# A change to a kernel

A Trainium2 kernel in raw Bass. Each change is traced through the code before it is run; then its result is given, and at the end why.

## The inputs

From the reference program:

~~~python
D_MODEL = 1024
BATCH = 1
SEQ = 256
DEPTH = 2
GRID_W = 64
CTX_LEN = 256
N_MIXERS = 3
Q_BLOCK = 128
ROPE_THETA = 10000.0
NORM_EPS = 1e-6
N_MOD = 6
MLA_HEADS = 8
MLA_Q_LORA = 512
MLA_KV_LORA = 256
MLA_NOPE = 128
MLA_ROPE = 64
MLA_V = 128
CONV_WIDTH = 3
CONV_DIM = D_MODEL
GQA_HEADS = 16
GQA_KV_HEADS = 8
GQA_HEAD_DIM = 128
MOE_GROUPS = 4
MOE_EXPERTS_PER_GROUP = 8
MOE_EXPERTS = MOE_GROUPS * MOE_EXPERTS_PER_GROUP
MOE_TOP_K = 2
MOE_FF = 512
MOE_BLOCK = 128
HEAD_DIM = 64
ATTN_Q_HEADS = D_MODEL // (2 * HEAD_DIM)
ATTN_KV_HEADS = max(1, ATTN_Q_HEADS // 4)
RET_HEADS = D_MODEL // (2 * HEAD_DIM)
ATTN_WIDTH = ATTN_Q_HEADS * HEAD_DIM
KV_WIDTH = ATTN_KV_HEADS * HEAD_DIM
RET_WIDTH = RET_HEADS * HEAD_DIM
MIX_WIDTH = ATTN_WIDTH + RET_WIDTH
IN_WIDTH = ATTN_WIDTH + 2 * KV_WIDTH + 4 * RET_WIDTH
WINDOW = 128
ATTN_BLOCK = 128
RET_CHUNK = 128
RET_THETA = 10000.0
D_FF = ((8 * D_MODEL // 3 + 127) // 128) * 128
LN_EPS = 1e-5
GN_EPS = 1e-6
def setup_inputs(seed=0):
    out = dict(first_inputs(seed))
    for name, value in second_inputs(seed + 1).items():
        if name != "x":
            out[name + "_2"] = value
    return out
def setup_inputs(seed=0):
    import zlib
    import numpy as np
    out = dict(_drawn_inputs(seed))
    spreads = {}
    factors = {'mla_g_q': 8.0,
     'mla_g_kv': 6.688,
     'moe_b_group': 12.473,
     'attn_sinks_2': 37.618,
     'norm_ffn_g': 3.768,
     'moe_b_expert': 6.032}
    for name, (base, spread) in spreads.items():
        noise = np.random.default_rng([zlib.crc32(name.encode()), seed]).standard_normal(out[name].shape)
        drawn = base * np.exp(spread * noise) if base else spread * noise
        out[name] = __import__('jax').numpy.asarray(drawn.astype(out[name].dtype))
    for name, factor in factors.items():
        out[name] = (out[name] * factor).astype(out[name].dtype)
    return out
~~~

## The kernel

This version passes the check below. Parts that the changes do not touch are left out, as marked.

~~~python
from contextlib import ExitStack
import concourse.bass as bass
import numpy as np
from concourse import mybir
F32 = mybir.dt.float32
F32R = mybir.dt.float32r
I32 = mybir.dt.int32
BF16 = mybir.dt.bfloat16
ACT = mybir.ActivationFunctionType
ALU = mybir.AluOpType
X = mybir.AxisListType.X
P = 128
# ... lines 13 to 30 left out
D_FF = 2816
FFT = D_FF // P
HD = 64
AH, AKV, RH = 8, 2, 8
ALPHA = (2 * LAYERS) ** 0.25
LN_EPS, GN_EPS = 1e-5, 1e-6
MASKED = -1e30
RING = 6
SLOT = 4096
RING_2 = 4
EXTRA = 4
AHEAD = 4
A_PLACE = RING + EXTRA
SPARE_PLACE = A_PLACE + 1
RING_2_ORDER = (1, 3, 2, 0)
SCRATCH = 256
UNIT = 1024
# ... lines 48 to 54 stand in the diff
    return EXPERTS + 2 * tokens // (CAP + 1) + 2
def shape_constants():
    f = np.float32
    ident = np.eye(P, dtype=f)
    ones = np.ones((P, P), f)
    before = np.triu(np.ones((P, P), f), 1)
    iota = np.tile(np.arange(P, dtype=f), (P, 1))
    lane = np.arange(P)[:, None] + P * np.arange(4)[None, :]
    place = np.concatenate([2 * lane + 1, 2 * lane + 2, lane + 1], axis=1).astype(f)
    half = (np.arange(P)[:, None] // CAP - 2).astype(f)
    base = np.concatenate([ident, ones, before, iota, place, half], axis=1)
    def angles(pos, half, theta):
        freq = theta ** (-np.arange(half, dtype=f) / f(half))
        return (pos.astype(f)[:, None] * freq[None, :].astype(f)).astype(f)
    rows, cols = np.repeat(np.arange(TL // GRID_W), GRID_W), np.tile(np.arange(GRID_W), TL // GRID_W)
    quarter = ROPE // 4
    ang = np.concatenate([angles(p, quarter, f(10000.0)).T for p in (rows, rows, cols, cols)], axis=0)
# ... lines 72 to 93 left out
            turn_r[b + 2 * i, b + 2 * i + 1] = 1.0
    head_mean = np.kron(np.eye(2, dtype=f), np.full((HD, HD), 1.0 / HD, f))
    q, k = np.arange(P)[:, None], np.arange(P)[None, :]
    own = np.where(q >= k, 0.0, MASKED).astype(f)
    prev = np.where(q - k + P < P, 0.0, MASKED).astype(f)
    mask = np.concatenate([own, prev, own], axis=1)
    log_gamma = np.log1p(-np.exp2(-5.0 - np.arange(RH, dtype=f))).astype(f)
    diff = np.arange(TL, dtype=f)[None, :] - np.arange(P, dtype=f)[:, None]
    decay = [np.where(diff >= 0, np.exp(np.maximum(diff, 0.0) * g), 0.0).astype(f) for g in log_gamma]
    mix = np.concatenate([np.cos(a), np.sin(a), np.cos(r), np.sin(r), turn_a, turn_r, head_mean, mask,
                          ones / f(D)] + decay, axis=1).astype(f)
    return base, mla, mix
VEC = {}
VEC_WIDTH = 0
for _name, _width in (("cond", 2 * KD), ("b_mod", 2 * 48), ("norm_mix", 2 * KD), ("norm_ffn", 2 * KD),
                      ("final", KD), ("g_q", 4), ("g_kv", 2), ("conv", 3 * KD), ("ln", LAYERS * 6 * KD),
                      ("router", 2 * KD * 36), ("router_bias", 2 * 36), ("sinks", LAYERS * AH)):
# ... lines 111 to 118 stand in the diff
    made = []
    def __init__(self, sem, base=0, per_turn=0):
        self.sem, self.base, self.n, self.per_turn = sem, base, base, per_turn
        Signal.made.append(self)
class Lane:
    def __init__(self, eng, line, spare):
        self.eng, self.line, self.spare, self.turn, self.last = eng, line, spare, None, None
    def wait(self, signal, value):
        value += signal.base
        if self.turn is not None and signal.per_turn:
            value = self.turn * signal.per_turn + value
        self.eng.wait_ge(signal.sem, value)
    def inc(self, ins, signal=None):
        signal = signal or self.line
        ins.then_inc(signal.sem, 1)
        signal.n += 1
        self.last = (signal, signal.n - signal.base)
# ... lines 136 to 141 left out
def program(nc, xT, vec, base_c, mla_c, mix_c, cond_c, w, out):
    ctx = ExitStack()
    with ctx:
# ... lines 145 to 177 left out
        ps = ctx.enter_context(nc.psum_tensor("ps", [P, 8, 512], F32))
# ... lines 179 to 202 left out
        loop_line = {"act": sig("loop_line_act", ACT_PER_LAYER), "dve": sig("loop_line_dve", DVE_PER_LAYER)}
        loads, frees, arrivals, place_of, before = [], [], [], [], []
# ... lines 205 to 214 left out
        def plan(src, shape, freed_by, at=None):
            n = len(loads)
            if at is None:
# ... lines 218 to 241 left out
        def slot_ready(L, n, later=0):
# ... lines 243 to 245 left out
        def begin(L, name):
            s = counters[name]
            if s:
                value = 3 * s
                if L.turn is not None:
# ... lines 251 to 270 left out
        class Opening:
            SLOTS = 4
            def __init__(self):
# ... lines 274 to 280 left out
                self.var = shared("norm_var", 1)
# ... lines 282 to 322 left out
            def act(self, L):
# ... lines 324 to 335 left out
                L.eng.wait_ge(self.var.sem, 1)
# ... lines 337 to 345 left out
            def dve(self, L):
# ... lines 347 to 353 left out
                L.inc(v.tensor_scalar(RS[:, 0, :], ps[:, 6, :], 1.0 / D, NORM_EPS, ALU.mult, ALU.add), self.var)
# ... lines 355 to 368 left out
        def stream_weights(L, weights, bank, signal, half_in=None):
# ... lines 370 to 420 left out
        WEIGHT_SUMS = SPARE[:, KD * (TL + 4):KD * (TL + 4) + 2 * RAW_UNITS].rearrange("p (u a) -> p u a", a=2)
# ... lines 422 to 424 left out
        def raw_columns(L, gain, bias):
            cols = RAW_HIGH[:, :, TL:TL + 4]
            L.inc(L.eng.tensor_scalar(cols[:, :, 0], gain, -1.0, None, ALU.mult))
            L.inc(L.eng.tensor_scalar(cols[:, :, 2], gain if bias is None else bias, 0.0 if bias is None else 1.0, None, ALU.mult))
# ... lines 429 to 431 left out
            if bias is None:
# ... lines 433 to 441 left out
        def raw_products(L, stage, u, bank):
            L.wait(stage.w_split, u + 1)
            wh, wl = stage.parts(u)
            for k in range(KD):
                if u == 0:
                    L.wait(stage.raw_split, k + 1)
# ... lines 448 to 450 left out
            L.inc(mm, stage.w_used)
        def correct_raw(L, stage, u, bank, o, signal=None):
            stage.units_used(L, u + 1)
# ... lines 454 to 459 left out
        class EarlyLayerNorm:
            FIRST = 4
            def __init__(self, i):
# ... lines 463 to 472 left out
                self.var = shared("norm_var", 1, 3)
# ... lines 474 to 476 left out
                self.raw = raw_stream(3, 1) if i == 2 else raw_stream(1, 1)
# ... lines 478 to 481 left out
            def own_tiles(self, L):
                return () if not self.raw or self.goes_on(L) else (KD - 1,)
# ... lines 484 to 498 left out
            def act_raw(self, L, k):
                if self.raw and self.goes_on(L):
                    L.wait(self.centred, k + 1)
                    keep_raw_high(L, LN_OFF[:, k, :], self.gain(k), k, self.raw)
            def dve_raw(self, L, k):
                if self.raw and self.goes_on(L):
                    keep_raw_low(L, LN_OFF[:, k, :], self.gain(k), k, self.raw)
# ... lines 506 to 511 left out
            def act(self, L):
                load_table(L, ACT.Sqrt)
                self.act_square(L, KD - 1)
                self.act_raw(L, KD - 1)
                L.wait(self.mean, 1)
                L.inc(L.eng.activation(LN_MEAN_SQ, ps[:, 6, 0:TL], ACT.Square), self.kept)
                L.inc(L.eng.copy(LN_MEAN, ps[:, 6, 0:TL]), self.kept)
                L.wait(self.var, 1)
                L.inc(L.eng.activation(RS[:, 0, 0:TL], RS[:, 0, 0:TL], ACT.Sqrt), self.std)
                stage, later = self.next
                on = self.goes_on(L)
                if on:
                    stage.round_weights(L, UNITS - 1, later)
                    if self.raw:
                        stage.round_weights(L, UNITS, later)
                for k in range(KD):
                    L.wait(self.scaled, k + 1)
                    L.inc(L.eng.activation(XT[:, k, 0:TL], XT[:, k, 0:TL], ACT.Identity,
# ... lines 530 to 539 stand in the diff
                    L.join()
                    other = XT[:, 0, 0:TL] if k == 1 else LN_SUM
                    L.inc(L.eng.tensor_tensor(LN_SUM, other, XT[:, k, 0:TL], ALU.add), self.ready if k == self.FIRST - 1 else None)
            def dve_centre(self, L, k):
                L.wait(self.kept, 1)
                L.inc(L.eng.tensor_tensor(LN_OFF[:, k, :], XT[:, k, 0:TL], LN_CENTRE, ALU.subtract), self.centred)
            def dve_sum(self, L, k):
                L.join()
                other = LN_OFF[:, self.FIRST, :] if k == self.FIRST + 1 else LN_SUM
                L.inc(L.eng.tensor_tensor(LN_SUM, other, LN_OFF[:, k, :], ALU.add), self.ready if k == KD - 2 else None)
            def dve_sum_square(self, L, k):
                L.wait(self.squares, k + 1)
                L.join()
                other = LN_SQ[:, 0, :] if k == 1 else LN_SQUARES
                L.inc(L.eng.tensor_tensor(LN_SQUARES, other, LN_SQ[:, k, :], ALU.add), self.ready if k == KD - 2 else None)
            def dve(self, L):
                for k in (KD - 2, KD - 1):
# ... lines 557 to 559 left out
                L.inc(L.eng.scalar_tensor_tensor(out=RS[:, 0, 0:TL], in0=ps[:, 7, 0:TL], scalar=LN_EPS / ALPHA ** 2, in1=LN_MEAN_SQ,
                                                 op0=ALU.add, op1=ALU.subtract), self.var)
                own = self.own_tiles(L)
                for k in own:
                    L.wait(self.kept, 3)
                    L.inc(L.eng.tensor_tensor(LN_OFF[:, k, :], LN_OFF[:, k, :], LN_MEAN, ALU.subtract))
                L.wait(self.std, 1)
                L.inc(L.eng.reciprocal(RS[:, 0, 0:TL], RS[:, 0, 0:TL]))
                L.join()
                stage, later = self.next
                on = self.goes_on(L)
                if self.raw and on:
                    stage.split_weights(L, UNITS - 1, later)
                for k in range(KD):
                    if k not in own:
                        L.wait(self.less_mean, k + 1)
                    L.inc(L.eng.scalar_tensor_tensor(out=XT[:, k, 0:TL], in0=LN_OFF[:, k, :],
                                                     scalar=LNP[:, 2 * self.i * KD + k:2 * self.i * KD + k + 1],
                                                     in1=RS[:, 0, 0:TL], op0=ALU.mult, op1=ALU.mult), self.scaled)
                    if k >= 2 and on:
# ... lines 580 to 590 stand in the diff
                if self.raw and self.goes_on(L):
                    L.wait(self.raw[1], KD)
                for k in range(KD):
                    if k in self.own_tiles(L):
                        continue
                    d = LN_OFF[:, k, :]
                    L.inc(L.eng.tensor_tensor(d, d, LN_MEAN, ALU.subtract), self.less_mean)
        x_high, x_split = sig("x_high"), sig("x_split")
        def stream_split(use, per_turn):
            return [Signal(s.sem, KD * use, 3 * KD * per_turn) for s in (x_high, x_split)]
        def stream_high(L, made, k, signals):
            L.wait(made, k + 1)
            L.inc(L.eng.copy(XS[:, 0, k, :], XT[:, k, 0:TL]), signals[0])
        def stream_low(L, k, signals):
            L.wait(signals[0], k + 1)
            L.inc(L.eng.tensor_tensor(XS[:, 1, k, :], XT[:, k, 0:TL], high(XS[:, 0, k, :]), ALU.subtract), signals[1])
        ROUTER_SHIFT = RS[:, 0, 0:KD * 36].rearrange("p (k n) -> p k n", k=KD)
# ... lines 608 to 610 left out
        class TokenNorm:
            def __init__(self, l):
# ... lines 613 to 616 left out
                self.var = shared("norm_var", 1)
# ... lines 618 to 678 left out
            def act(self, L):
                load_table(L, ACT.Sqrt)
                begin(L, "act")
                L.wait(self.var, 1)
                L.inc(L.eng.activation(TOKEN_ROOT, TOKEN_ROOT, ACT.Sqrt), self.std)
                end(L, "act")
            def dve(self, L):
                begin(L, "dve")
                L.wait(self.sums, 2)
                L.inc(L.eng.tensor_scalar(TOKEN_ROOT, ps[:, 5, 0:4].rearrange("p (t a) -> p t a", a=2)[:, :, 0], 1.0 / D, NORM_EPS,
                                          ALU.mult, ALU.add), self.var)
# ... lines 690 to 694 left out
        class Norm:
            def __init__(self, name, l, which, tokens):
                self.l, self.which, self.T = l, which, tokens
                plain = which == 2
                self.raw = raw_stream(0, 0)
# ... lines 700 to 702 left out
                self.var = shared("norm_var", 1)
# ... lines 704 to 717 left out
            def act_raw(self, L, k):
                keep_raw_high(L, XT[:, k, 0:TL], vcol("final", KD)[:, k:k + 1], k, self.raw)
            def dve_raw(self, L, k):
                keep_raw_low(L, XT[:, k, 0:TL], vcol("final", KD)[:, k:k + 1], k, self.raw)
            BUSY = {2: 4}
            def pe(self, L):
                if self is norms[4]:
                    self.before_sums = 3 * counters["pe"]
                    counters["pe"] += 1
                    return
                begin(L, "pe")
                keep_busy(L, self.BUSY.get(norms.index(self), 0), 7)
                end(L, "pe")
            def act(self, L):
                load_table(L, ACT.Sqrt)
                begin(L, "act")
                T = self.T
                if self is norms[4]:
                    for u in range(2, UNITS + 1):
                        ffns[0].round_weights(L, u)
                L.wait(self.var, 1)
                L.inc(L.eng.activation(RS[:, 0, 0:T], RS[:, 0, 0:T], ACT.Sqrt), self.std)
                if self is norms[2]:
                    for k in range(KD):
                        L.wait(self.scaled, k + 1)
# ... lines 743 to 751 stand in the diff
                T = self.T
                if self is norms[4]:
                    L.inc(L.eng.memset(LN_MEAN, 0.0))
                    for u in range(2, UNITS):
                        ffns[0].split_weights(L, u)
                L.wait(self.sums, 1)
                L.inc(L.eng.tensor_scalar(RS[:, 0, 0:T], ps[:, self.bank, 0:T], 1.0 / D, NORM_EPS, ALU.mult, ALU.add), self.var)
                if self is norms[4]:
                    ffns[0].split_weights(L, UNITS)
                if self is norms[2]:
                    conv.split_weights(L, 1)
                L.wait(self.std, 1)
                L.inc(L.eng.reciprocal(RS[:, 0, 0:T], RS[:, 0, 0:T]))
                L.join()
                for k in range(KD):
                    if self is norms[2]:
                        L.inc(L.eng.scalar_tensor_tensor(out=A[:, k, 0:T], in0=XT[:, k, 0:T], scalar=GAIN[self.l][:, self.which, k, 0:1],
                                                         in1=RS[:, 0, 0:T], op0=ALU.mult, op1=ALU.mult), self.scaled)
                    else:
                        L.inc(L.eng.scalar_tensor_tensor(out=XT[:, k, 0:T], in0=XT[:, k, 0:T],
                                                         scalar=vcol("final", KD)[:, k:k + 1], in1=RS[:, 0, 0:T],
# ... lines 773 to 778 stand in the diff
                        L.inc(L.eng.scalar_tensor_tensor(out=CONV_XS[:, 1, k, :], in0=A[:, k, 0:T], scalar=self.shift(k),
                                                         in1=high(CONV_XS[:, 0, k, :]), op0=ALU.add, op1=ALU.subtract), conv.x_split)
                    conv.split_weights(L, CONV_AHEAD)
# ... lines 782 to 788 stand in the diff
                self.i = i
                self.banks = (2, 3)
                self.split = stream_split(i + 1, 1)
                self.raw = raw_stream(2, 1)
                self.mean_kept = sig("ln1_mean_kept", 1)
                self.mean = shared("ln_mean", 1, 3)
                self.centred = shared("ln_centred", KD, 3)
                self.squares = shared("norm_sq_act", KD, 3)
                self.sums = shared("norm_sums", 1, 3)
                self.var = shared("norm_var", 1, 3)
                self.std = shared("norm_std", 1, 3)
                self.scaled = shared("norm_scaled", KD, 3)
                self.done = shared("norm_done", KD, 3)
            def mean_tile(self, L, added, k, value=None):
                if k == 0:
                    L.eng.wait_ge(mix_in.sem, 32)
                L.wait(added, value or k + 1)
                mm = L.eng.matmul(ps[:, self.banks[0], 0:TL], MEAN, XT[:, k, 0:TL], start=k == 0, stop=k == KD - 1)
                if k == KD - 1:
                    L.inc(mm, self.mean)
            def pe_sums(self, L):
                for k in range(KD):
                    L.wait(self.squares, k + 1)
                    mm = L.eng.matmul(ps[:, self.banks[1], 0:TL], MEAN, LN_TILES[:, k, TL:TA], start=k == 0, stop=k == KD - 1)
                L.inc(mm, self.sums)
            def pe(self, L):
                end(L, "pe")
            def gain(self, k):
                return LNP[:, 2 * self.i * KD + k:2 * self.i * KD + k + 1]
            def act_raw(self, L, k):
                keep_raw_high(L, XT[:, k, 0:TL], self.gain(k), k, self.raw)
            def dve_raw(self, L, k):
                keep_raw_low(L, XT[:, k, 0:TL], self.gain(k), k, self.raw)
            def act(self, L):
                load_table(L, ACT.Sqrt)
                L.wait(self.mean, 1)
                L.inc(L.eng.copy(LN_MEAN, ps[:, self.banks[0], 0:TL]), self.mean_kept)
                for k in range(KD):
# ... lines 827 to 833 stand in the diff
                    L.wait(self.scaled, k + 1)
                    L.inc(L.eng.activation(XT[:, k, 0:TL], XT[:, k, 0:TL], ACT.Identity,
                                           bias=LNP[:, (2 * self.i + 1) * KD + k:(2 * self.i + 1) * KD + k + 1]), self.done)
# ... lines 837 to 854 stand in the diff
                for k in range(KD):
                    L.inc(L.eng.scalar_tensor_tensor(out=XT[:, k, 0:TL], in0=LN_TILES[:, k, 0:TL],
                                                     scalar=LNP[:, 2 * self.i * KD + k:2 * self.i * KD + k + 1],
                                                     in1=RS[:, 0, 0:TL], op0=ALU.mult, op1=ALU.mult), self.scaled)
                    if k >= 2:
# ... lines 860 to 866 stand in the diff
        COND_ROW = take(D)
        COND = take(KD * 32).rearrange("p (k n) -> p k n", k=KD)
        MLAC = take(2 * TL + P)
        SMALL = take(16)
        PTL = [take(4 * P).rearrange("p (k t) -> p k t", k=4) for _ in range(2)]
        CQ = take(4 * TL).rearrange("p (c t) -> p c t", c=4)
        KT = take(HEADS * TA).rearrange("p (h t) -> p h t", h=HEADS)
        V = take(4 * D).rearrange("p (t c) -> p t c", t=4)
        latents_at = take.used()
        CKV = take(2 * TA).rearrange("p (c t) -> p c t", c=2)
        after_latents = take(2 * TA)
        assert latents_at - HEADS * TA - 4 * D <= EXTRA_AT + SLOT
        KPE = take(TA)
        QRAW, T1, QR = (take(TL) for _ in range(3))
        QN = take(2 * TL).rearrange("p (j t) -> p j t", j=2)
        PL = [arena[:, latents_at + i * 2 * TA:latents_at + (i + 1) * 2 * TA].rearrange("p (j n) -> p j n", j=2) for i in range(2)]
        SQ = [after_latents[:, 0:TA], after_latents[:, TA:2 * TA]]
# ... lines 884 to 888 left out
        class Mla:
            PAIRS, UNITS_Q = 4, 8
            def __init__(self, later):
# ... lines 892 to 897 left out
                self.var = shared("norm_vars", 2)
# ... lines 899 to 930 left out
            def pe(self, L):
# ... lines 932 to 962 left out
                L.eng.wait_ge(self.var.sem, 1)
# ... lines 964 to 975 left out
                for t in range(4):
# ... lines 977 to 983 left out
                    if t == 1:
                        L.eng.wait_ge(self.var.sem, 2)
# ... lines 986 to 1082 left out
            def act(self, L):
# ... lines 1084 to 1086 left out
                for i in range(7):
# ... lines 1088 to 1095 left out
                    if i == 4:
                        L.eng.wait_ge(self.var.sem, 1)
                        L.inc(act.activation(RS[:, 0, :], RS[:, 0, :], ACT.Sqrt), self.std)
                for i in range(16):
                    if i == 8:
                        L.eng.wait_ge(self.var.sem, 2)
# ... lines 1102 to 1157 left out
            def dve(self, L):
# ... lines 1159 to 1165 left out
                def normalise_latents(i):
# ... lines 1167 to 1169 left out
                    L.inc(dve.tensor_scalar(rs, ps[:, 5 + i, 0:TL if i else TA], 1.0 / width, NORM_EPS, ALU.mult, ALU.add), self.var)
# ... lines 1171 to 1270 left out
        class Moe:
            def __init__(self, l, tokens, norm, order):
# ... lines 1273 to 1299 left out
                self.hidden = sig(f"moe{l}_hidden")
# ... lines 1301 to 1364 left out
            def pe(self, L):
# ... lines 1366 to 1422 left out
                def expert(turn, a):
# ... lines 1424 to 1427 left out
                    with pe.Fori(lo, hi) as b:
# ... lines 1429 to 1435 left out
                        mm.then_inc(self.hidden.sem, 1)
# ... lines 1437 to 1473 left out
                if self.next_norm is not norms[4]:
# ... lines 1475 to 1481 left out
            def act(self, L):
# ... lines 1483 to 1503 left out
                def expert(turn, a):
                    lo, hi = self.range_of(act, turn, a)
                    with act.Fori(lo, hi) as b:
                        act.wait_ge(self.hidden.sem, b + 1)
# ... lines 1508 to 1516 left out
                if self.next_norm is norms[2]:
                    for i in range(CONV_AHEAD):
                        conv.round_weights(L, i)
                if self.next_norm is norms[4]:
                    for u in range(2):
                        ffns[0].round_weights(L, u)
                for i, k in enumerate(self.ADDED):
                    L.wait(self.x_added, i + 1)
                    if self.next_norm is norms[4]:
# ... lines 1526 to 1528 left out
            def dve(self, L):
# ... lines 1530 to 1690 left out
                if self.next_norm is norms[4]:
                    raw_columns(L, vcol("final", KD), None)
                    ffns[0].split_weights(L, 0)
                for i in range(2):
                    L.wait(self.combined, i + 1)
                    for k in self.ADDED[4 * i:4 * i + 4]:
# ... lines 1697 to 1699 left out
                        if self.next_norm is norms[4] and k >= 2:
                            norms[4].dve_raw(L, k - 2)
                if self.next_norm is norms[2]:
                    conv.split_weights(L, 0)
                if self.next_norm is norms[4]:
                    for k in (KD - 2, KD - 1):
                        norms[4].dve_raw(L, k)
                    ffns[0].split_weights(L, 1)
# ... lines 1708 to 1724 left out
        class Conv:
# ... lines 1726 to 1743 left out
            def round_weights(self, L, i):
                if i % 4 == 0:
                    slot_ready(L, self.slots[i // 4])
                if i >= UNITS:
                    L.eng.wait_ge(self.tiles.sem, i - UNITS + 1)
                L.inc(L.eng.copy(self.parts(i)[0], self.unit(i)), self.w_high)
            def split_weights(self, L, i):
                L.wait(self.w_high, i + 1)
                high_part, low_part = self.parts(i)
                L.inc(L.eng.tensor_tensor(low_part, self.unit(i), high(high_part), ALU.subtract), self.w_split)
# ... lines 1754 to 1801 left out
            def act(self, L):
                act = L.eng
                begin(L, "act")
                for i in range(CONV_AHEAD + 1, UNITS):
                    self.round_weights(L, i)
                for i in range(4 * KD):
# ... lines 1808 to 1815 left out
                    if i + UNITS < 4 * KD:
                        self.round_weights(L, i + UNITS)
# ... lines 1818 to 1883 left out
        retained_at = KD * (TL + 4) + 2 * RAW_UNITS
# ... lines 1885 to 1911 left out
        class Ffn:
            def __init__(self, ln, use, gu, dn):
# ... lines 1914 to 1921 left out
                self.entry = lns[1] if use else None
                self.low_kept = shared("ffn_low_kept", 2 * FFT - RAW_UNITS, 2)
# ... lines 1924 to 1926 left out
                self.hidden = shared("ffn_hidden", FFT, 2)
# ... lines 1928 to 1946 left out
                n = self.first + FFT // 2 + m
                tiles = range(KD * third, min(KD * (third + 1), FFT))
                wv = slot(n)[:, 0:FFT * P].rearrange("p (k n) -> p k n", k=FFT)
                return n, wv[:, tiles.start:tiles.stop, :], tiles
            def parts(self, u):
                count = len(self.unit(u)[2])
                return [WS[:, j, u % UNITS, 0:count * P].rearrange("p (k n) -> p k n", k=count) for j in range(2)]
            def units_used(self, L, count):
                L.wait(self.w_used, count + UNITS)
            def round_weights(self, L, u, later=0):
                n, source, _ = self.unit(u)
                slot_ready(L, n, later)
                self.units_used(L, u + 1 - UNITS + later * SPLITS_PER_LAYER)
                L.inc(L.eng.copy(self.parts(u)[0], source), self.w_high)
            def split_weights(self, L, u, later=0):
                wh, wl = self.parts(u)
# ... lines 1963 to 1969 stand in the diff
                    wh, wl = self.parts(u)
                    tiles = self.unit(u)[2]
                    total = KD if u < 2 * FFT else FFT
                    for i, k in enumerate(tiles):
                        if u == RAW_UNITS:
                            L.wait(self.x_split, k + 1)
                        elif 2 * FFT <= u < 2 * FFT + 3:
                            L.wait(self.h_split, k + 1)
                        if u < FFN_UNITS - 3:
                            L.eng.matmul(ps[:, bank, :].rearrange("p (j t) -> p j t", j=2), wh[:, i, :], moving[:, :, k, :],
                                         start=k == 0, stop=False)
                        else:
                            for j in range(2):
                                L.eng.matmul(ps[:, bank, 0:TL], wh[:, i, :], moving[:, j, k, :], start=k == 0 and j == 0, stop=False)
# ... lines 1984 to 1992 stand in the diff
                    if u == 0 and not self.entry and L.turn == 0:
                        norms[4].pe_sums(L, moes[1].ADDED)
# ... lines 1995 to 2002 stand in the diff
                    if m >= 2:
                        L.wait(self.y_added, m - 1)
                    for third in range(3):
                        products(2 * FFT + 3 * m + third, 4 + m % 2, HS)
                        if m == self.ln.FIRST and third == 1:
                            self.ln.pe_centre(L)
                end(L, "pe")
            def act(self, L):
                act = L.eng
                def round_weights(u):
                    if u < FFN_UNITS:
                        self.round_weights(L, u)
                def round_hidden(f):
                    L.wait(self.hidden, f + 1)
                    L.inc(act.copy(HS[:, 0, f, :], HF[f % 2]), self.h_high)
                def keep_low(u, o, bank, signal):
                    self.units_used(L, u + 1)
# ... lines 2020 to 2032 stand in the diff
                        L.inc(act.activation(SA[f % 2], SA[f % 2], ACT.Silu, bias=WEIGHT_SUMS[:, 2 * f, 1:2]), self.silu)
                    else:
                        L.inc(act.activation(SA[f % 2], SA[f % 2], ACT.Silu), self.silu)
                        L.wait(self.h_split, f - 1)
                        keep_low(2 * f + 1, HF[f % 2], self.bank(2 * f + 1), self.low_kept)
                round_hidden(FFT - 1)
                for m in range(KD):
                    for third in range(3):
                        round_weights(2 * FFT + UNITS + 3 * m + third)
                        if m == self.ln.FIRST and third == 1:
                            self.ln.act_centre(L)
                        if m == KD - 3 and third == 0:
                            for k in range(4):
                                self.ln.act_square(L, k)
                            for k in range(2):
                                self.ln.act_raw(L, k)
# ... lines 2049 to 2057 left out
                stage, later = self.next
                for u in range(UNITS - 1):
                    if self.ln.goes_on(L):
                        stage.round_weights(L, u, later)
                    if u == 0:
                        self.ln.act_square(L, KD - 2)
                        for k in (KD - 3, KD - 2):
                            self.ln.act_raw(L, k)
                end(L, "act")
            def dve(self, L):
                v = L.eng
                def split_weights(u):
                    if u < FFN_UNITS:
                        self.split_weights(L, u)
                def sum_parts(u, o, signal=None):
                    L.wait(self.low_kept, u + 1 - RAW_UNITS)
                    L.inc(v.tensor_tensor(o, o, ps[:, self.bank(u), 0:TL], ALU.add), signal)
                def correct(u, o, signal=None):
                    correct_raw(L, self, u, self.bank(u), o, signal)
                def split_hidden(f):
                    L.wait(self.h_high, f + 1)
                    L.inc(v.tensor_tensor(HS[:, 1, f, :], HF[f % 2], high(HS[:, 0, f, :]), ALU.subtract), self.h_split)
# ... lines 2080 to 2090 stand in the diff
                    L.join()
                    if raw:
                        L.inc(v.scalar_tensor_tensor(out=HF[f % 2], in0=HF[f % 2], scalar=WEIGHT_SUMS[:, 2 * f + 1, 1:2],
                                                     in1=SA[f % 2], op0=ALU.add, op1=ALU.mult), self.hidden)
                    else:
                        L.inc(v.tensor_tensor(HF[f % 2], SA[f % 2], HF[f % 2], ALU.mult), self.hidden)
                split_hidden(FFT - 1)
                stage, later = self.next
                on = self.ln.goes_on(L)
                if self.ln.raw and on:
                    raw_columns(L, LNP[:, 2 * self.ln.i * KD:(2 * self.ln.i + 1) * KD],
                                LNP[:, (2 * self.ln.i + 1) * KD:(2 * self.ln.i + 2) * KD])
                for m in range(KD):
                    for third in range(3):
                        split_weights(2 * FFT + UNITS + 3 * m + third)
                        if m == KD - 3 and third == 0:
                            for k in range(1, 4):
# ... lines 2108 to 2122 left out
                    else:
                        if on:
                            stage.split_weights(L, 0, later)
                        self.ln.dve_sum_square(L, m - 1)
                        if on:
                            stage.split_weights(L, 1, later)
# ... lines 2129 to 2142 left out
                if on:
                    for u in range(2, UNITS - 1):
                        stage.split_weights(L, u, later)
# ... lines 2146 to 2148 left out
        class Mixer:
# ... lines 2150 to 2152 left out
            def __init__(self, ln):
# ... lines 2154 to 2161 left out
                self.raw = shared("rope_raw", 13, 1)
# ... lines 2163 to 2182 left out
                self.var = sig("mix_var", 2)
# ... lines 2184 to 2217 left out
            def round_weights(self, L, u, later=0):
                n, source = self.unit(u)
                slot_ready(L, n, later)
                self.units_used(L, u + 1 - UNITS + later * SPLITS_PER_LAYER)
                L.inc(L.eng.copy(self.parts(u)[0], source), self.w_high)
            def split_weights(self, L, u, later=0):
                high_part, low_part = self.parts(u)
                L.wait(self.w_high, u + 1 + later * SPLITS_PER_LAYER)
                L.inc(L.eng.tensor_tensor(low_part, self.unit(u)[1], high(high_part), ALU.subtract), self.w_split)
# ... lines 2227 to 2246 left out
            def pe(self, L):
                pe = L.eng
                def products(u, out_ap, x_ready=None):
                    L.wait(self.w_split, u + 1)
                    high_part, low_part = self.parts(u)
                    for k in range(KD):
                        if x_ready:
                            L.wait(x_ready, k + 1)
                        for weights, x in ((high_part, 0), (high_part, 1), (low_part, 0)):
                            mm = pe.matmul(out_ap, weights[:, k, :], XS[:, x, k, :], start=k == 0 and x == 0 and weights is high_part,
                                           stop=k == KD - 1 and weights is low_part)
                    L.inc(mm, self.w_used)
                def project(i):
                    if i >= 2:
                        L.wait(self.raw, i - 1)
# ... lines 2262 to 2270 left out
                def turn(i):
                    L.wait(self.raw, i + 1)
# ... lines 2273 to 2282 left out
                def retention_values(q):
# ... lines 2284 to 2288 left out
                    for t in range(2):
                        for i in range(2):
                            k = 2 * q + i
                            for weights, x in ((high_part, 0), (high_part, 1), (low_part, 0)):
                                mm = pe.matmul(ps[:, 5 + t, :], XS[:, x, k, t * P:(t + 1) * P], weights[:, i, :],
                                               start=k == 0 and x == 0 and weights is high_part,
                                               stop=k == KD - 1 and weights is low_part)
# ... lines 2296 to 2332 left out
                L.wait(lns[0].var, 1)
# ... lines 2334 to 2390 left out
                def y_products(m, k, last=False):
# ... lines 2392 to 2394 left out
                    for weights, x in ((high_part, 0), (high_part, 1), (low_part, 0)):
                        mm = pe.matmul(self.y_tile(m), weights[:, k - first, cols], YS[:, k, x, :],
                                       start=m % 2 == 0 and k == 0 and x == 0 and weights is high_part,
                                       stop=m % 2 == 1 and k == KD - 1 and weights is low_part)
# ... lines 2399 to 2451 left out
            def act(self, L):
                act = L.eng
                begin(L, "act")
                def keep_raw(i):
                    part, u = self.ROTATED[i][0], self.unit_of(i)
                    if u is None:
# ... lines 2458 to 2463 left out
                    L.inc(act.activation(RAW[i % 2], self.tile(i), ACT.Copy, scale=scale), self.raw)
                    if u is not None:
                        self.round_weights(L, u + UNITS)
# ... lines 2467 to 2481 left out
                for i in range(self.STEPS):
                    if i < self.VALUE_STEP:
                        keep_raw(i)
                    elif i < self.STEPS - 1:
                        self.round_weights(L, VALUE_UNIT + UNITS + i - self.VALUE_STEP)
                    if i == 0:
                        for u in (RAW_GATES + 2, RAW_GATES + 3):
                            self.round_weights(L, u)
# ... lines 2490 to 2508 left out
                def root(half):
                    L.wait(self.var, half + 1)
# ... lines 2511 to 2514 left out
                self.round_weights(L, Y_UNIT + 3)
# ... lines 2516 to 2524 left out
                self.round_weights(L, B_UNIT)
                square(1)
                self.round_weights(L, B_UNIT + 1)
                root(1)
                self.round_weights(L, B_UNIT + 2)
                round_gated(0)
                self.round_weights(L, B_UNIT + 3)
                round_gated(1)
                for i in range(4):
                    ffns[1].round_weights(L, i)
# ... lines 2535 to 2538 left out
            def dve(self, L):
# ... lines 2540 to 2542 left out
                def rotate(i):
                    part, t = self.ROTATED[i]
                    cos, sin = (COS_A, SIN_A) if i < 5 else (COS_R, SIN_R)
                    L.wait(self.raw, i + 1)
# ... lines 2547 to 2632 left out
                def variance(half):
# ... lines 2634 to 2636 left out
                    L.inc(v.tensor_scalar(ROOTS[:, half, :], ROOTS[:, half, :], 1.0 / HD, GN_EPS, ALU.mult, ALU.add), self.var)
# ... lines 2638 to 2674 left out
                for i in range(4):
# ... lines 2676 to 2679 left out
                    if i < 2:
                        ffns[1].split_weights(L, i)
# ... lines 2682 to 2686 left out
        later = LaterMods()
# ... lines 2688 to 2696 left out
        ffns = [Ffn(lns[0], 0, "ffn1_w_gu_2", "ffn1_w_down_2")]
        mixer = Mixer(lns[1])
        ffns.append(Ffn(lns[2], 1, "ffn2_w_gu_2", "ffn2_w_down_2"))
        ffns[0].next = lns[0].next = (mixer, 0)
        lns[1].next = (ffns[1], 0)
        ffns[1].next = lns[2].next = (ffns[0], 1)
        for l in range(LAYERS):
            before_layer = [s.n for s in slot_in]
            ffns[0].plan(l)
            mixer.plan(l)
            ffns[1].plan(l)
# ... lines 2708 to 2711 left out
        layer = [ffns[0], lns[0], mixer, lns[1], ffns[1], lns[2]]
# ... lines 2713 to 2715 left out
        def _(sp):
# ... lines 2717 to 2719 left out
            def load(n):
                if before[n] is not None and frees[before[n]][1]:
# ... lines 2722 to 2730 left out
            while n < len(loads):
                moe = next((m for m in moes if m.first == n), None)
                if moe is None:
# ... lines 2734 to 2736 left out
                for n in range(moe.first, moe.first + 3 * AHEAD):
                    if place_of[n] == late[2] and moe is moes[1]:
                        sp.wait_ge(conv.tiles.sem, conv.y_first)
                    if place_of[n] == late[0]:
                        if moe is moes[0]:
# ... lines 2742 to 2751 left out
                def load_expert(turn, a):
                    e = turn * AHEAD + a
                    blocks = blocks_through(e)
                    sp.wait_ge(moe.hidden.sem, blocks)
# ... lines 2756 to 2807 left out
        def _(pe):
            L = Lane(pe, line["pe"], spare)
            pe.sem_inc(ffns[0].w_used.sem, UNITS)
# ... lines 2811 to 2820 left out
        def _(dve):
# ... lines 2822 to 2829 left out
            for l in range(LAYERS):
# ... lines 2831 to 2839 left out
                assert loop_line["dve"].n == (DVE_PER_LAYER, DVE_LAST)[l], (l, loop_line["dve"].n)
# ... lines 2841 to 2897 left out
~~~

## The check

Each version is built for the chip and then run in the instruction-level simulator with its race detector on. The run must end, and the outputs must be finite and agree with the reference within bounds. A version can fail by a data race, a semaphore race, a deadlock, NaN or inf, wrong values, a read of memory that it has not written, or a refusal by the build. The simulator fills memory that was never written with NaN and refuses most reads of bytes that still belong to an earlier tile. The race detector takes semaphore waits and drains, with what follows from them, as order. Queue order serves between TensorE's matmuls and transposes, except in the row-tile case below; on another engine it does not order a compute instruction's write after an earlier compute instruction's read, whatever the distance. It also counts as data races, when nothing orders them, two engines on one PSUM bank and 32-partition quadrant, reads included; two matmuls from different row tiles of one tiling mode into one bank and quadrant; and two Pool instructions in which different Q7 cores both read or both write the same 16 partitions, the cores being counted from each operand's start partition. A wait on an engine's compute instruction covers its earlier compute instructions. Most reads of SBUF or PSUM bytes last written under another tensor's name are refused, padding included.

## Change 1, to the kernel above

~~~diff
--- before.py
+++ after.py
@@ -48,7 +48,7 @@
 UNITS = (RING - RING_2) * SLOT // (2 * UNIT)
 MIXER_UNITS = 4 * 5 + KD
 CONV_AHEAD = 2
-RAW_UNITS = 4
+RAW_UNITS = 6
 FFN_UNITS = 2 * FFT + KD * 3
 FIRST_BYTE = SCRATCH + 256
 def blocks_of(tokens):
@@ -111,8 +111,8 @@
     VEC[_name] = VEC_WIDTH
     VEC_WIDTH += _width
 ACT_PER_LAYER = 7
-DVE_PER_LAYER = 172
-DVE_LAST = 169
+DVE_PER_LAYER = 180
+DVE_LAST = 177
 SPLITS_PER_LAYER = 2 * FFN_UNITS + MIXER_UNITS
 assert SPLITS_PER_LAYER % UNITS == 0
 class Signal:
@@ -530,10 +530,12 @@
                                            bias=LNP[:, (2 * self.i + 1) * KD + k:(2 * self.i + 1) * KD + k + 1]), self.done)
                     if k and on:
                         stream_high(L, self.done, k - 1, self.split)
+                    if k == 3 and on and stage is ffns[0]:
+                        stage.round_weights(L, UNITS + 1, later)
                 if on:
                     stream_high(L, self.done, KD - 1, self.split)
-                    if self.raw:
-                        stage.round_weights(L, UNITS + 1, later)
+                    for u in (2, 3) if stage is ffns[0] else (1,):
+                        stage.round_weights(L, UNITS + u, later)
                 end(L, "act")
             def dve_first(self, L, k):
                 if k:
@@ -580,11 +582,13 @@
                         stream_low(L, k - 2, self.split)
                     if k == 3 and on and self.raw:
                         stage.split_weights(L, UNITS, later)
+                    if k == 6 and on and stage is ffns[0]:
+                        stage.split_weights(L, UNITS + 1, later)
                 if on:
                     for k in (KD - 2, KD - 1):
                         stream_low(L, k, self.split)
-                if on:
-                    stage.split_weights(L, UNITS + 1, later)
+                    for u in (2, 3) if stage is ffns[0] else (1,):
+                        stage.split_weights(L, UNITS + u, later)
                 end(L, "dve")
             def pool(self, L):
                 L.wait(self.kept, 3)
@@ -743,9 +747,11 @@
                         L.inc(L.eng.activation(CONV_XS[:, 0, k, :], A[:, k, 0:T], ACT.Identity, bias=self.shift(k)), conv.x_high)
                     conv.round_weights(L, CONV_AHEAD)
                 else:
+                    ffns[0].round_weights(L, UNITS + 1)
                     for k in range(KD):
                         stream_high(L, self.scaled, k, self.split)
-                    ffns[0].round_weights(L, UNITS + 1)
+                    for u in (UNITS + 2, UNITS + 3):
+                        ffns[0].round_weights(L, u)
                 end(L, "act")
             def dve(self, L):
                 begin(L, "dve")
@@ -773,6 +779,8 @@
                                                          op0=ALU.mult, op1=ALU.mult), self.scaled)
                         if k >= 2:
                             stream_low(L, k - 2, self.split)
+                        if k == 4:
+                            ffns[0].split_weights(L, UNITS + 1)
                 if self is norms[2]:
                     for k in range(KD):
                         L.eng.wait_ge(conv.x_high.sem, k + 1)
@@ -782,7 +790,8 @@
                 if self.which == 2:
                     for k in (KD - 2, KD - 1):
                         stream_low(L, k, self.split)
-                    ffns[0].split_weights(L, UNITS + 1)
+                    for u in (UNITS + 2, UNITS + 3):
+                        ffns[0].split_weights(L, u)
                 end(L, "dve")
         class LayerNorm:
             def __init__(self, i):
@@ -827,7 +836,8 @@
                     L.wait(self.centred, k + 1)
                     L.inc(L.eng.activation(LN_TILES[:, k, TL:TA], LN_TILES[:, k, 0:TL], ACT.Square), self.squares)
                 stage, later = self.next
-                stage.round_weights(L, UNITS, later)
+                for u in (UNITS, UNITS + 1):
+                    stage.round_weights(L, u, later)
                 L.wait(self.var, 1)
                 L.inc(L.eng.activation(RS[:, 0, 0:TL], RS[:, 0, 0:TL], ACT.Sqrt), self.std)
                 for k in range(KD):
@@ -837,18 +847,19 @@
                     if k:
                         stream_high(L, self.done, k - 1, self.split)
                 stream_high(L, self.done, KD - 1, self.split)
-                stage.round_weights(L, UNITS + 1, later)
+                for u in (UNITS + 2, UNITS + 3):
+                    stage.round_weights(L, u, later)
                 end(L, "act")
             def dve(self, L):
                 L.wait(self.mean_kept, 1)
                 for k in range(KD):
                     L.inc(L.eng.tensor_tensor(LN_TILES[:, k, 0:TL], XT[:, k, 0:TL], LN_MEAN, ALU.subtract), self.centred)
                 stage, later = self.next
-                stage.split_weights(L, UNITS - 2, later)
-                stage.split_weights(L, UNITS - 1, later)
+                for u in (UNITS - 2, UNITS - 1, UNITS):
+                    stage.split_weights(L, u, later)
                 L.wait(self.sums, 1)
                 L.inc(L.eng.tensor_scalar(RS[:, 0, 0:TL], ps[:, self.banks[1], 0:TL], LN_EPS / ALPHA ** 2, None, ALU.add), self.var)
-                stage.split_weights(L, UNITS, later)
+                stage.split_weights(L, UNITS + 1, later)
                 L.wait(self.std, 1)
                 L.inc(L.eng.reciprocal(RS[:, 0, 0:TL], RS[:, 0, 0:TL]))
                 L.join()
@@ -860,7 +871,8 @@
                         stream_low(L, k - 2, self.split)
                 for k in (KD - 2, KD - 1):
                     stream_low(L, k, self.split)
-                stage.split_weights(L, UNITS + 1, later)
+                for u in (UNITS + 2, UNITS + 3):
+                    stage.split_weights(L, u, later)
                 end(L, "dve")
         take = carver()
         take(2 * TL)
@@ -1963,7 +1975,7 @@
                 L.wait(self.w_high, u + 1 + later * SPLITS_PER_LAYER)
                 L.inc(L.eng.tensor_tensor(wl, self.unit(u)[1], high(wh), ALU.subtract), self.w_split)
             def bank(self, u):
-                return 2 * (u // 2 % 3) + u % 2
+                return 2 * ((u // 2 + (2 if self.entry else 0)) % 4) + u % 2
             def pe(self, L):
                 def products(u, bank, moving):
                     L.wait(self.w_split, u + 1)
@@ -1984,9 +1996,6 @@
                         mm = L.eng.matmul(ps[:, bank, 0:TL], wl[:, i, :], moving[:, 0, k, :], start=False, stop=k == total - 1)
                     L.inc(mm, self.w_used)
                 for u in range(RAW_UNITS):
-                    if u == 2 and self.entry:
-                        L.wait(self.entry.var, 1)
-                        L.wait(self.entry.mean_kept, 1)
                     raw_products(L, self, u, self.bank(u))
                     if u == 0 and self.entry:
                         self.entry.pe_sums(L)
@@ -1995,8 +2004,11 @@
                         L.eng.wait_ge(stages_done.sem, norms[4].before_sums)
                         L.eng.sem_inc(stages_done.sem, 1)
                 for u in range(RAW_UNITS, 2 * FFT):
-                    if u >= 6:
-                        L.wait(self.hidden, u // 2 - 2)
+                    if u == RAW_UNITS and self.entry:
+                        L.wait(self.entry.var, 1)
+                        L.wait(self.entry.mean_kept, 1)
+                    if u >= 8:
+                        L.wait(self.hidden, u // 2 - 3)
                     products(u, self.bank(u), XS)
                 L.wait(self.hidden, FFT - 1)
                 for m in range(KD):
@@ -2020,13 +2032,14 @@
                     L.inc(act.copy(o, ps[:, bank, TL:2 * TL]), signal)
                 for f in range(FFT):
                     raw = 2 * f < RAW_UNITS
-                    if f:
+                    if f > 1:
                         round_weights(UNITS + 2 * f)
                     if not raw:
                         L.wait(self.hidden, f - 1)
                         keep_low(2 * f, SA[f % 2], self.bank(2 * f), self.low_kept)
                     if f:
                         round_hidden(f - 1)
+                    if f > 1:
                         round_weights(UNITS + 2 * f + 1)
                     L.wait(self.summed, f + 1)
                     if raw:
@@ -2080,11 +2093,12 @@
                 for f in range(FFT):
                     raw = 2 * f < RAW_UNITS
                     part = correct if raw else sum_parts
-                    if f:
+                    if f > 1:
                         split_weights(UNITS + 2 * f)
                     part(2 * f, SA[f % 2], self.summed)
                     if f:
                         split_hidden(f - 1)
+                    if f > 1:
                         split_weights(UNITS + 2 * f + 1)
                     part(2 * f + 1, HF[f % 2])
                     L.wait(self.silu, f + 1)
~~~

### Trace

1. Hunks in order.
- `RAW_UNITS` 4→6: `WEIGHT_SUMS`, `retained_at`, `low_kept` and the raw loops.
- `DVE_PER_LAYER` 172→180, `DVE_LAST` 169→177.
- EarlyLayerNorm act: unit 5 at k==3, units 6 and 7 at the end, when the stage is `ffns[0]`; otherwise unit 5 at the end.
- EarlyLayerNorm dve: split 5 at k==6, then 6 and 7.
- Norm act: unit 5 before the stream, 6 and 7 after. Norm dve: split 5 at k==4, then 6 and 7.
- LayerNorm act: units 4, 5, later 6, 7. Its dve: 2, 3, 4 before `sums`, 5 after `var`, 6 and 7 last.
- `bank`: four bank pairs, shifted by two pairs when `entry` is set.
- Ffn pe: waits on `entry.var` and `mean_kept` move to u==6; the `hidden` wait starts at u=8.
- Ffn act and dve: rounding and splitting inside the f loop start at f=2.

2. Unit order. `UNITS` = 2·4096/2048 = 4. `w_high` and `w_split` are counts, so both engines must take units as 0, 1, 2, and so on.
- Norm path: Moe act rounds 0, 1; Norm rounds 2, 3, 4, then 5, 6, 7; Ffn f=2 starts at `UNITS + 2 * f` = 8. Splits: Moe 0, 1; Norm 2, 3, 4, 5, 6, 7; Ffn 8.
- LayerNorm path: mixer rounds 0..3, then 4, 5, 6, 7. Splits: mixer 0, 1, then 2, 3, 4, 5, 6, 7.
- EarlyLayerNorm to `ffns[0]`: Ffn act 0..2, then 3, 4, 5, 6, 7; splits match. To the mixer: 3, 4, 5 as before.
No unit is skipped or doubled. At the last f, 21, units 46 and 47 are taken and the down loop starts at 2·22+4 = 48.

3. Can the early roundings deadlock? `units_used(L, u + 1 - UNITS)` makes round 4 need unit 0 used, 5 need 1, 6 need 2, 7 need 3.
LayerNorm: ACT issues all eight squares before round 4. PE does unit 0, then `pe_sums` waiting on those squares, then unit 1, whose split came from the mixer. Round 5 is therefore met. DVE's split 4 needs round 4, which needs only unit 0; then DVE waits on `sums`, already fed. ACT waits on `var`, issued by DVE before split 5, so no cycle forms.
Units 2 and 3 need splits 2 and 3, which precede `sums`; rounds 6 and 7 follow.

4. The same for Norm. ACT's round 5 stands after `std` and needs unit 1, which follows `norms[4].pe_sums`; DVE's split 5 at k==4 needs that round only. For EarlyLayerNorm, ACT rounds 5 after `scaled` 4 and `done` 3; DVE reaches split 5 at k==6, having issued `scaled` 4 earlier. Unit 1 waits on nothing DVE does after that. No cycle there either.

5. Bank reuse. `ffns[0]`: u=0..7 take banks 0..7, u=8 returns to 0. `u // 2 - 3` gives `hidden` 1 at u=8, so f=0's product has finished; DVE's earlier bank reads are covered by that instruction, and ACT's non-raw reads precede `sum_parts` through `low_kept`. Middle: u=20 (f=10) waits for 7, meaning f=6, the same pair. Last: u=42 (f=21) waits for 18, meaning f=17, the same pair.

6. `ffns[0]` now uses banks 6 and 7, where EarlyLayerNorm keeps mean and variance. Does unit 6 meet those readers? u==`RAW_UNITS` waits `x_split` k+1. The first low part follows a high copy by ACT, issued after ACT's two reads of `ps[:, 6]`, and a DVE multiply after DVE's read of `ps[:, 7]`. Both engines' reads are covered.
At m=4 `pe_centre` can write bank 6 again; the down units waited `h_split` through 22, so the gate products there are consumed.

7. Raw units 4 and 5 now write banks 4 and 5 without `x_split`. For Norm the line that fixes `self.bank` is left out, but unit 4 waits `w_split` 5, and DVE issues that split after reading `ps[:, self.bank, ...]`. So for units 4 and 5 any bank is safe. After `ffns[1]`, banks 4 and 5 held down outputs; unit 0 already waited on raw splits of all eight tiles, which come from the summed stream.

8. `ffns[1]` with the shift: u=0,1 → 4,5; 2,3 → 6,7; 4,5 → 0,1; 6,7 → 2,3. LayerNorm's `banks = (2, 3)` are first overwritten at u=6, exactly where the waits on `var` and `mean_kept` now stand. Mixer output banks: `y_tile` is left out, but `mean_tile` waits on the adds for every k before the FFN, so PE has seen all those reads. Down phase: f=20 holds 4,5, released by `L.wait(self.hidden, FFT - 1)`; f=21 holds 6,7, released before m=4 as in step 6.

9. A third raw f is new: f=2 makes DVE write `SA[0]` and `HF[0]` directly, where formerly ACT did so behind `hidden` and `h_split`. DVE queue order does not order a write after an earlier read. Is it ordered?
`SA[0]`: read by DVE in the f=0 multiply, signalling `hidden` 1. At f=1 `split_hidden(0)` waits `h_high` 1, which ACT gives after waiting `hidden` 1. Covered.
`HF[0]`: read by `split_hidden(0)` at f=1. After it DVE issues `part(3, HF[1])` and then `L.join()`, a wait on the lane's last instruction, which covers the earlier split. ACT's read of `HF[0]` is covered by `h_high`. Both writes are ordered.

10. f=3, the first plain one: ACT waits `hidden` 2 before `keep_low` on `SA[1]` and `h_split` 2 before `HF[1]`. `low_kept` is counted from `u + 1 - RAW_UNITS` = 1, with 44−6 = 38 per use. Consistent.

11. Weight slots: the low part is written only after `w_high`, which ACT gives after the unit four earlier was used, so WS reuse is ordered. `RAW_HIGH` fits before `WEIGHT_SUMS`, and the raw operands are read longer now; the next printed writers, `raw_columns` and later `keep_raw`, come after the gate phase.

12. Counts: four extra raw units per layer, 8 extra DVE increments, two each. The lines of `correct_raw` are left out, but the two constants rise alike, as they should since every layer runs both FFNs. `retained_at` grows by 4 columns, small. The raw formula is unchanged, so its accuracy should be alike.

13. The riskiest new access is DVE's f=2 overwrite of `HF[0]`, closed by `L.join()` at f=1; next the banks 6 and 7, closed by `x_split`. No fault was found on the printed lines; the forecast is that the check passes.

Verdict before the run: it passes the check (chance of passing: 83 in 100).

### Result

The version passed the check. It also gave the right result on a Trainium2 chip.

## Why change 1 passed

A near version failed with a data race:

~~~text
PsumBankConflict: PSUM bank conflict (core 0): PE WRITE(ps) and the earlier Activation READ(ps) both use PSUM bank 4, partitions 0-31, and nothing orders them: the earlier instruction is Activation instruction #586 and engine PE is only synchronized with Activation instructions through #584.
Prior Instruction I-1994 : ACT TensorCopy wait:S[split_used]>=47 out=[dt.float32@arena_60_set+11520:[[17496, 128], [1, 256]]] in=[dt.float32@ps_set+2304:[[4096, 128], [1, 256]]]  update:S[ffn_low_kept]++1
[cut]
~~~

From that version to this one:

~~~diff
--- before.py
+++ after.py
@@ -797,5 +797,5 @@
             def __init__(self, i):
                 self.i = i
-                self.banks = (0, 1)
+                self.banks = (2, 3)
                 self.split = stream_split(i + 1, 1)
                 self.raw = raw_stream(2, 1)
@@ -1976,5 +1976,5 @@
                 L.inc(L.eng.tensor_tensor(wl, self.unit(u)[1], high(wh), ALU.subtract), self.w_split)
             def bank(self, u):
-                return 2 * ((u // 2 + 1) % 4) + u % 2
+                return 2 * ((u // 2 + (2 if self.entry else 0)) % 4) + u % 2
             def pe(self, L):
                 def products(u, bank, moving):
~~~

The place most easily broken is the start of the down phase. It writes `4 + m % 2`, so m=0 starts bank 4. Before it the PE wait that reaches furthest is `L.wait(self.hidden, FFT - 1)`, which is 21 and frees banks up to f=20; the unit's own `w_split` 45 and first `h_split` wait reach no later. Unit 42 (f=21) may still be read; the wait for `h_split` 22 comes only at the third down unit.

So, with these waits, f=21 must stay off bank 4, and so off the pair 4, 5. `2 * ((u // 2 + (2 if self.entry else 0)) % 4) + u % 2` does that: 21 % 4 = 1 gives banks 2, 3 in `ffns[0]`; 23 % 4 = 3 gives 6, 7 in `ffns[1]`. The pair 4, 5 then belongs to f=18 or f=20, both covered by 21.

The near version used `(u // 2 + 1) % 4`; 22 % 4 = 2 puts f=21 on banks 4, 5. Its message fits: the ACT read starts at 2304 = 4·512+256, bank 4, and updates `ffn_low_kept`. Its wait `split_used` 47 is count 43 plus 4, that is unit 42, likely in `ffns[0]`. The PE instruction is not named; likely it is the first down matmul. The message supplies the bank rule, and the Trainium skill's PSUM page calls such a pairing a hardware error. That version on a chip: not run.

The trace in hindsight. The forecast was right. Step 8 reached the deciding spot, but for `ffns[1]` only: f=20 on 4, 5 released by `L.wait(self.hidden, FFT - 1)`, and f=21 on 6, 7. For `ffns[0]`, the likely site of the near failure, no step sets the last gate pair, banks 2 and 3, against down bank 4; steps 5 and 6 stop short of it.

Step 13 ranks the `HF[0]` overwrite first, although the near version failed on a bank.

Among the steps resting on left-out lines are 7 (the bank of Norm), 8 (`y_tile`), 9 (the body of `join`) and 12 (`correct_raw`). The pass settles those doubts for the simulator, and the chip result was right.

To carry over. When a change remaps PSUM banks of a pipelined loop, work out the bank of the last trip for each use and compare it with the first banks of the next phase, given what the wait between them covers.
